# A change to a kernel

A Trainium2 kernel in raw Bass. Each change is traced through the code before it is run; then its result is given, and at the end why.

## The inputs

From the reference program:

~~~python
D_MODEL = 1024
BATCH = 1
SEQ = 512
DEPTH = 2
DEC_BATCH = 1
DEC_SEQ = 64
PAST_LEN = 1024
CHUNK = 64
N_PREV_CHUNKS = 8
N_BAND = N_PREV_CHUNKS + 1
BAND_ROWS = N_PREV_CHUNKS * CHUNK
D_MIX = D_MODEL
HEADS_A = 8
HEAD_DIM_A = 64
WIDTH_A = HEADS_A * HEAD_DIM_A
HEADS_R = 4
HEAD_DIM_R = 128
WIDTH_R = HEADS_R * HEAD_DIM_R
N_PROJ = 3 * WIDTH_A + 4 * WIDTH_R
REL_CLIP = 2 * CHUNK
D_FF = -(-8 * D_MODEL // (3 * 256)) * 256
ROPE_BASE = 10000.0
RMS_EPS = 1e-6
GN_EPS = 1e-5
NEG_INF = -1e30
kernel_name = "hybrid_band_attn_retention_stream_step"
_drawn_inputs = setup_inputs
def setup_inputs(seed: int = 0) -> dict:
    key = jax.random.key(seed)
    ks = jax.random.split(key, 16)
    a_rows = min(BAND_ROWS, PAST_LEN)
    nrm = lambda k, shape, s: jax.random.normal(k, shape, jnp.float32) * s
    return {
        "x_prompt": nrm(ks[0], (BATCH, SEQ, D_MODEL), 1.0),
        "x_sample": nrm(ks[1], (DEC_BATCH, DEC_SEQ, D_MODEL), 1.0),
        "cache_a_k": nrm(ks[2], (DEPTH, DEC_BATCH, a_rows, HEADS_A, HEAD_DIM_A), 1.0),
        "cache_a_v": nrm(ks[3], (DEPTH, DEC_BATCH, a_rows, HEADS_A, HEAD_DIM_A), 1.0),
        "state_ret": nrm(ks[4], (DEPTH, DEC_BATCH, HEADS_R, HEAD_DIM_R, HEAD_DIM_R), 0.5),
        "norm_mix": 1.0 + nrm(ks[5], (DEPTH, D_MODEL), 0.02),
        "w_in": nrm(ks[6], (DEPTH, D_MODEL, N_PROJ), D_MODEL ** -0.5),
        "q_norm": 1.0 + nrm(ks[7], (DEPTH, HEAD_DIM_A), 0.02),
        "k_norm": 1.0 + nrm(ks[8], (DEPTH, HEAD_DIM_A), 0.02),
        "rel_table": nrm(ks[9], (DEPTH, HEADS_A, 2 * REL_CLIP + 1), 0.1),
        "ret_norm": 1.0 + nrm(ks[10], (DEPTH, WIDTH_R), 0.02),
        "w_out": nrm(ks[11], (DEPTH, D_MIX, D_MODEL), D_MIX ** -0.5),
        "norm_ffn": 1.0 + nrm(ks[12], (DEPTH, D_MODEL), 0.02),
        "w_gate": nrm(ks[13], (DEPTH, D_MODEL, D_FF), D_MODEL ** -0.5),
        "w_up": nrm(ks[14], (DEPTH, D_MODEL, D_FF), D_MODEL ** -0.5),
        "w_down": nrm(ks[15], (DEPTH, D_FF, D_MODEL), D_FF ** -0.5),
    }
def setup_inputs(seed=0):
    import zlib
    import numpy as np
    out = dict(_drawn_inputs(seed))
    spreads = {}
    factors = {'q_norm': 8.0,
     'k_norm': 2.693,
     'rel_table': 4.834,
     'ret_norm': 4.476,
     'norm_ffn': 2.759,
     'cache_a_k': 8.0,
     'cache_a_v': 8.0}
    for name, (base, spread) in spreads.items():
        noise = np.random.default_rng([zlib.crc32(name.encode()), seed]).standard_normal(out[name].shape)
        drawn = base * np.exp(spread * noise) if base else spread * noise
        out[name] = __import__('jax').numpy.asarray(drawn.astype(out[name].dtype))
    for name, factor in factors.items():
        out[name] = (out[name] * factor).astype(out[name].dtype)
    return out
~~~

## The kernel

This version passes the check below. Parts that the changes do not touch are left out, as marked.

~~~python
import concourse.bass as bass
from concourse import mybir
from contextlib import ExitStack
F32 = mybir.dt.float32
F32R = mybir.dt.float32r
ALU = mybir.AluOpType
ACT = mybir.ActivationFunctionType
P = 128
DEPTH = 2
D = 1024
KD = D // P
SEQ, DEC = 512, 64
TOK = SEQ + DEC
HALF = TOK // 2
QT = SEQ // P
TT = QT + 1
HA, DA = 8, 64
HR, DR = 4, 128
WA, WR = HA * DA, HR * DR
# ... lines 20 to 23 left out
FT = DFF // P // GROUPS
U_IN = (3 * WA + 4 * WR) // P
U_OUT = D // P
U_LAYER = U_IN + U_OUT + GROUPS * U_OUT
KH = KD // 2
SEVEN = 7
G_PROD = SEVEN * FT
RING = 2
# ... lines 32 to 34 left out
EV = RING + KD
# ... lines 36 to 50 left out
def tok(t):
    return slice(t * P, t * P + rows(t))
# ... lines 53 to 60 left out
def build(nc, x_prompt, x_sample, cache_k, cache_v, state_in, norm_mix, w_in, q_norm, k_norm, rel_table,
# ... lines 62 to 64 left out
    with ctx:
        ROW = TOK * 4
        base = (nc.sbuf_base + 31) // 32 * 32
        A_X = base
        A_MIX = A_X + KD * ROW
        A_SH = A_MIX + 2 * KD * ROW
        A_W = A_SH + 2 * KD * ROW + 2 * FT * ROW
        UNIT = FT * P * 4
        A_ATT = A_W + 3 * RING * UNIT
# ... lines 74 to 76 left out
        def place(name, shape, dt, at):
            return nc.alloc_sbuf_tensor_at(name, shape, dt, offset=at)
        nc.alloc_sbuf_tensor("arena", [P, (A_MISC - base) // 4], F32)
        x = place("x", [P, KD, TOK], F32, A_X)
        mix = place("mix", [P, KD, 2, TOK], F32R, A_MIX)
        qk = place("qk", [P, 2 * WA // P, TOK], F32, A_SH)
# ... lines 83 to 87 left out
        vt = place("vt", [P, 4, TOK], F32, A_SH + 12 * ROW)
        qk_ret = place("qk_ret", [P, 8, TOK], F32, A_SH + 16 * ROW)
        A_T = A_SH + 24 * ROW
        va = place("va", [P, TT, WA], F32, A_T)
# ... lines 92 to 117 left out
        assert A_FIRST + 2 * KD * P * 4 <= A_ACT + 2 * FT * ROW
        mix_sq = qk_ret
        next_sq = place("next_sq", [P, KD, TOK], F32, A_SH)
        SLOT = KH * P * 4
        A_HI = A_W + 4 * SLOT
        A_LO = A_HI + 6 * SLOT
        A_RAW2 = A_MIX + 2 * KD * ROW - 4 * SLOT
        assert A_LO + 6 * SLOT <= A_ATT and 3 * KH * 2 * HROW <= 2 * KD * ROW - 4 * SLOT
# ... lines 126 to 131 stand in the diff
        lo_down = [place(f"lo_down{i}", [P, FT, P], F32R, A_LO + DOWN_AT * i) for i in range(RING)]
        pair_raw = [place(f"pair_raw{i}", [P, 2, 2, KH * P], F32, at) for i, at in enumerate((A_W, A_RAW2))]
        first_raw = place("first_raw", [P, 2, 2, KH * P], F32, A_FIRST)
        A_PAIR = A_ATT + 4 * SLOT
        FACTORS = ("S2", "S1", "A11", "A12", "S3", "S4")
        f_hi = {name: place(f"hi_{name}", [P, KH, P], F32R, A_HI + SLOT * i) for i, name in enumerate(FACTORS)}
        f_lo = {name: place(f"lo_{name}", [P, KH, P], F32R, A_LO + SLOT * i) for i, name in enumerate(FACTORS)}
        f_hi["A22"] = place("hi_A22", [P, KH, P], F32R, A_PAIR)
        f_lo["A22"] = place("lo_A22", [P, KH, P], F32R, A_PAIR + SLOT)
        w_sum = {name: place(f"sum_{name}", [P, KH * P], F32, at) for name, at in (
            ("S1", A_STRIP), ("S2", A_STRIP + SLOT), ("S3", A_PAIR + 2 * SLOT), ("S4", A_PAIR + 3 * SLOT))}
# ... lines 143 to 151 left out
        sc = place("sc", [P, RING, 2, SEQ], F32, A_ATT)
        pt = place("pt", [P, RING, 2, SEQ], F32, A_ATT + RING * 2 * SEQ * 4)
        work = place("work", [P, 3, TOK], F32, A_ATT)
        swap = place("swap", [P, TOK], F32, A_ATT + RING * 2 * SEQ * 4)
        p_ret = place("p_ret", [P, RING, TOK], F32, A_ATT)
        qd = place("qd", [P, RING, TOK - P], F32, A_ATT + RING * TOK * 4)
# ... lines 158 to 163 stand in the diff
        pt_c = place("pt_c", [P, 2, SEQ], F32, A_HI + 2 * SLOT)
        pt_dec = place("pt_dec", [P, SEQ], F32, A_PT + 4 * W_A * 4)
        pt_own = place("pt_own", [P, P], F32, A_LO + 2 * SLOT + 2 * W_A * 4)
        assert 4 * W_A + SEQ <= 2 * RING * SEQ and 2 * SEQ * 4 <= 2 * SLOT and (2 * W_A + P) * 4 <= 2 * SLOT
        sc_dec = sc.rearrange("p r a b -> p r (a b)")
        strip_odd = place("strip_odd", [P, 2, STRIP], F32, A_STRIP)
        strips = (strip_even, strip_odd)
        att = [place(f"att{p}", [P, 2, TOK], F32R, at) for p, at in enumerate((A_T, A_T + 2 * ROW, A_S2, A_STRIP))]
        assert 2 * 2 * ROW <= TT * WA * 4 and 2 * ROW <= RING * STRIP * 4
# ... lines 173 to 178 left out
        inv = sb("inv", [P, TT])
# ... lines 180 to 188 left out
        ps = ctx.enter_context(nc.psum_tensor("ps", [P, 8, 512], F32))
        def sem(name):
            return ctx.enter_context(nc.semaphore(name))
        raw_loaded = [sem(f"raw_loaded{s}") for s in range(RING)]
        hi_done, lo_done, w_used, evacuated = sem("hi_done"), sem("lo_done"), sem("w_used"), sem("evacuated")
# ... lines 194 to 199 left out
        h_hi, h_lo, sq_done, sq_sum = sem("h_hi"), sem("h_lo"), sem("sq_done"), sem("sq_sum")
        half_ps, half_out = sem("half_ps"), sem("half_out")
        rms_stat, rms_root, rms_inv, rms_bcast, rms_row = (sem(n) for n in (
# ... lines 203 to 205 left out
        qk_stat, qk_root, qk_inv, qk_hi, qk_lo, qk_bcast, qk_normed = (sem(n) for n in (
            "qk_stat", "qk_root", "qk_inv", "qk_hi", "qk_lo", "qk_bcast", "qk_normed"))
        ret_ready, tok_ps, tok_evac, g_silu = (sem(n) for n in ("ret_ready", "tok_ps", "tok_evac", "g_silu"))
# ... lines 209 to 216 left out
        qbd_zero, qbd_ready, spread_in_sb, spread_set = sem("qbd_zero"), sem("qbd_ready"), sem("spread_in_sb"), sem("spread_set")
# ... lines 218 to 233 left out
        passed = {e.engine: sem(f"passed_{i}") for i, e in enumerate((nc.gpsimd, nc.scalar, nc.vector, nc.tensor, nc.sync))}
        y_ps, y_out = sem("y_ps"), sem("y_out")
        y_copied = [sem(f"y_copied{i}") for i in range(2)]
        y_last = sem("y_last")
        att_moved = sem("att_moved")
        rows_set = sem("rows_set")
        last_ps, last_x, qk_gains_in = sem("last_ps"), sem("last_x"), sem("qk_gains_in")
# ... lines 241 to 246 stand in the diff
        cos, sin = cst[:, C_COS:C_COS + SEQ], cst[:, C_SIN:C_SIN + SEQ]
        def dense(s):
            return ps[:, 2 * s:2 * s + 2, 0:HALF]
        def halves(ap):
            return ap.rearrange("p (a b) -> p a b", a=2)
        def head_rows(h):
            return slice(DA * (h % 2), DA * (h % 2) + DA)
        def x_count(l, which):
            return U_LAYER * l + (RING if which == 0 else U_IN + EV)
        def wait_apart(eng, *waits):
            for semaphore, count in waits:
                eng.wait_ge(semaphore, count)
            eng.sem_inc(passed[eng.engine], 1)
# ... lines 260 to 265 stand in the diff
        OPERAND.update({name: (sums_b, i) for i, name in enumerate(("T2", "T3", "T4"))})
        FIRST_PAIRS = (("A11", "S1", "A12", "S2", "S4", "S3"), ("A11", "S1", "S2", "A12", "S4", "S3"))
        STEPS = ("A11", "A22", "S2", "S1", "A12", "S3", "S4")
        FACTOR_OF = {"A11": "B11", "A12": "B21", "A22": "T4", "S1": "T1", "S2": "T2", "S3": "T3", "S4": "B22"}
        class Pair:
            def __init__(self, i, off, g):
# ... lines 272 to 296 left out
        ITEMS_A = [(p, tiles) for p in range(PAIRS) for tiles in TILES_A]
        NA = len(ITEMS_A)
        STEPS_A = NA + 2
        FIRST_HALF = 3 * WA // P
# ... lines 301 to 304 left out
        assert FIRST_R == 2 * (UNITS_H - HR)
        NORM_ORDER = [j + 4 * i for j in range(4) for i in range(2)]
        def probs_home(p, tiles):
            return {0: pt_a[p % 2], 2: pt_b, 3: pt_c, QT: pt_dec}[tiles[0]]
        def ahead(k):
            return k % IA == 1 and IA < k < NA
        def opening(k):
            return ahead(k + 1)
        def score_bank(k):
            return 6 if ahead(k) else 2
        def keys_of(tiles):
# ... lines 316 to 322 stand in the diff
            return i % 2 if i < FIRST_R else 6 + i % 2
        def prompt_rows(ap, n):
            dims = [list(d) for d in ap.ap]
            return bass.AP(tensor=ap.tensor, offset=ap.offset, ap=[dims[0], [0, n]] + dims[1:])
        SPARE = HALF
        CUT = 3 * P
# ... lines 329 to 332 left out
        def ret_tok(t):
            return tok(t) if t < QT else LATE
        def tok_rows(group, t):
            return P if group == 2 else rows(t)
        @block.sync
        def _(sp):
            sp.dma_start(cst[:, C_ID:C_ID + P], const[:, C_ID:C_ID + P]).then_inc(ident_in, 16)
            def load(slot, n, src, dst, also=0):
                sp.wait_ge(hi_done, n + 1 + also)
                sp.wait_ge(lo_done, n + 1 + also)
                sp.dma_start(dst[slot][:], src).then_inc(raw_loaded[slot], 16)
            def load_in(l, c, s, also=0):
                load(s, U_LAYER * l + c + s,
                     w_in[l].rearrange("(k p) n -> p k n", p=P)[:, :, bass.ds((c + s) * P, P)], raw_of, also)
            for s in range(KD // 2):
                c = slice(2 * P * s, 2 * P * s + 2 * P)
                sp.dma_start(stage[:, 0:QT, c], x_prompt[0].rearrange("(t p) d -> p t d", p=P)[:, :, c]).then_inc(x_in[s], 16)
                if s == 0:
                    load_in(0, 0, 0, also=1)
                if s:
                    sp.dma_start(stage[0:DEC, QT, c], x_sample[0][:, c]).then_inc(x_rest_in[s - 1], 16)
            for l in range(DEPTH):
# ... lines 355 to 361 stand in the diff
                sp.wait_ge(tok_evac, 3 * TT * l + TT)
                sp.dma_start(nv_prompt[l, 0].rearrange("(t p) h d -> p t (h d)", p=P), va[:, 0:QT, :]).then_inc(va_out, 16)
                sp.dma_start(nv_sample[l, 0].rearrange("p h d -> p (h d)"), va[0:DEC, QT, :]).then_inc(va_out, 16)
                with sp.Fori(VALUES_AT // 2, U_IN // 2) as c2:
                    c = 2 * c2
                    for s in range(2):
                        load_in(l, c, s)
                def load_out(c, s):
                    load(s, U_LAYER * l + FIRST_OUT + c + s,
                         w_out[l].rearrange("(k p) n -> p k n", p=P)[:, :, bass.ds((c + s) * P, P)], raw_of)
# ... lines 372 to 374 left out
                wait_apart(sp, (evacuated, U_LAYER * l + U_IN + EV + 1))
                wait_apart(sp, (att_moved, 16 * PAIRS * (l + 1)))
# ... lines 377 to 383 left out
                for g in range(GROUPS):
# ... lines 385 to 392 left out
                    def load_next(n):
                        old = n.prev().prev()
                        wait_apart(sp, (f_lo_done, made + n.prev().at("A22") + 1))
                        wait_apart(sp, (w_summed, summed + old.count(4, 4)))
                        for i, w in enumerate((w_gate, w_up)):
                            load_pair(n, i, w)
                    if g:
                        wait_apart(sp, (lo_done, before + U_OUT))
                        for i, w in enumerate((w_gate, w_up)):
                            load_pair(Pair(0, 0, g), i, w)
                    if g == 0:
                        wait_apart(sp, (w_used, before + U_OUT))
                    else:
                        wait_apart(sp, (lo_done, before + U_OUT - 1))
# ... lines 407 to 421 left out
                    for s in range(2):
                        wait_apart(sp, (f_lo_done, made + (LAST.at("A22") if s == 0 else G_PROD - 1) + 1))
                        wait_apart(sp, (w_summed, summed + 4 * (FT - 1 + s)))
# ... lines 425 to 429 left out
            for c in range(KD - 1):
                cols = slice(P * c, P * c + P)
                sp.wait_ge(y_copied[0], c + 1)
                sp.dma_start(y_tok[:, :, cols], stage[:, 0:QT, cols]).then_inc(y_out, 16)
                sp.wait_ge(y_copied[1], c + 1)
                sp.dma_start(y_sample[0][:, cols], stage[0:DEC, QT, cols]).then_inc(y_out, 16)
            cols = slice(P * KD - P, P * KD)
            sp.wait_ge(y_copied[0], KD)
            sp.dma_start(y_tok[:, 2:QT, cols], stage[:, 2:QT, cols]).then_inc(y_out, 16)
            sp.wait_ge(y_copied[1], KD)
            sp.dma_start(y_sample[0][:, cols], stage[0:DEC, QT, cols]).then_inc(y_out, 16)
            sp.wait_ge(y_last, 1)
            sp.dma_start(y_prompt[0][0:P, cols], stage[:, 0, cols]).then_inc(y_out, 16)
            sp.wait_ge(y_out, 16 * (2 * KD + 2))
            sp.wait_ge(ka_out, 32 * DEPTH)
            sp.wait_ge(va_out, 32 * DEPTH)
            for s in range(RING):
                sp.wait_ge(st_stored[s], 2 * 16 * HR // RING * DEPTH)
        @block.gpsimd
        def _(pool):
            pool.dma_start(work[0:DEPTH * HA, 2, 0:2 * REL + 1], rel_table.rearrange("l h r -> (l h) r")).then_inc(rel_in, 16)
            at = DEPTH * (KD + WR // P)
            for src in (q_norm, k_norm):
                for half in range(2):
                    pool.dma_start(gain_rows[at:at + DEPTH, DA * half:DA * half + DA], src).then_inc(qk_gains_in, 16)
# ... lines 455 to 460 left out
            for l in range(DEPTH):
# ... lines 462 to 481 left out
                wait_apart(pool, (w_used, U_LAYER * l + RING + 1))
# ... lines 483 to 489 left out
                wait_apart(pool, (qk_normed, 8 * l + 8))
# ... lines 491 to 495 left out
                wait_apart(pool, (tok_evac, 3 * TT * l + 2 * TT))
# ... lines 497 to 504 left out
                for h in range(HR):
                    if h == HR - 1:
                        wait_apart(pool, (w_used, U_LAYER * l + U_IN + RING))
                        wait_apart(pool, (ot_lo, PAIRS * l + PAIRS))
                        for p in range(PAIRS):
                            pool.dma_start(mix[:, p, :, :], att[p][:]).then_inc(att_moved, 16)
# ... lines 511 to 514 left out
        def _(eng):
            def hi(slot, count, n, dst, src):
                eng.wait_ge(raw_loaded[slot], count)
                eng.wait_ge(w_used, n + 1)
                nc.scalar.activation(dst[slot][:], src[slot][:], ACT.Copy).then_inc(hi_done, 1)
            def norm_in(l, which, dst, k):
                eng.wait_ge(evacuated, x_count(l, which) + k + 1)
                nc.scalar.activation(dst[:, k, 0, :], x[:, k, :], ACT.Copy,
                                     scale=gain[:, which * KD + k:which * KD + k + 1]).then_inc(h_hi, 1)
            def square_in(l, which, sq, k):
                eng.wait_ge(evacuated, x_count(l, which) + k + 1)
# ... lines 526 to 532 left out
            def tok_copy(l, group, dst, t):
                eng.wait_ge(tok_ps, 3 * TT * l + TT * group + tok_order(group).index(t) + 1)
                r = tok_rows(group, t)
                nc.scalar.activation(dst[0:r, t, :], ps[0:r, tok_bank(group, t), :], ACT.Copy).then_inc(tok_evac, 1)
# ... lines 537 to 546 left out
            for k in range(KD):
                eng.wait_ge(x_ps, k + 1)
                nc.scalar.activation(x[:, k, HEAD:TOK], ps[:, 5 + 2 * (k % 2), 0:TOK - HEAD], ACT.Copy).then_inc(x_tail, 1)
# ... lines 550 to 558 left out
            for l in range(DEPTH):
# ... lines 560 to 564 left out
                for n in range(8):
                    if n >= 3:
                        unit_hi(n + 1)
                    eng.wait_ge(evacuated, U_LAYER * l + n + EV + 1)
                    nc.scalar.activation(mix_sq[:, n, :], qk[:, n, :], ACT.Square).then_inc(sq_done, 1)
# ... lines 570 to 573 left out
                nc.scalar.activation(qk_root_col[:, 0:SEQ], ps[:, 6, :], ACT.Sqrt, scale=1.0 / DA,
                                     bias=cst[:, C_EPS:C_EPS + 1])
                nc.scalar.activation(qk_root_col[:, SEQ:TOK], ps[:, 7, 0:DEC], ACT.Sqrt, scale=1.0 / DA,
                                     bias=cst[:, C_EPS:C_EPS + 1]).then_inc(qk_root, 1)
                unit_hi(11)
                unit_hi(12)
                eng.wait_ge(spread_in_sb, 16 * l + 16)
                nc.scalar.activation(spread_r[:], spread[:], ACT.Copy).then_inc(spread_set, 1)
                eng.wait_ge(qk_inv, l + 1)
                nc.scalar.activation(qk_hi_row[:], qk_col, ACT.Copy).then_inc(qk_hi, 1)
# ... lines 584 to 595 stand in the diff
                def attn_out(p):
                    eng.wait_ge(pv_done, NA * l + IA * (p + 1))
                    nc.scalar.activation(q_rev[:, p, 0:SEQ].rearrange("p (t q) -> p t q", t=QT),
                                         backwards(ps[:, 6, :].rearrange("p (t q) -> p t q", t=QT), P), ACT.Copy)
                    nc.scalar.activation(q_rev[:, p, SEQ:TOK], backwards(ps[:, 7, 0:DEC], DEC), ACT.Copy).then_inc(ot_out, 1)
                def probs_out(k):
                    p, tiles = ITEMS_A[k]
                    eng.wait_ge(pt_ps, NA * l + k + 1)
                    homes = 2 if tiles[0] == 0 else 1
                    if p >= homes:
                        eng.wait_ge(pv_done, NA * l + IA * (p - homes + 1))
                    home = probs_home(p, tiles)
                    if tiles[0] < QT:
                        w = keys_of(tiles)[-1][1].stop
                        nc.scalar.activation(home[:, :, 0:w], ps[:, 4:6, 0:w], ACT.Copy).then_inc(pt_out, 1)
                    else:
                        nc.scalar.activation(home[:], ps[:, 4, :], ACT.Copy)
                        nc.scalar.activation(pt_own[0:DEC, :], ps[0:DEC, 5, 0:P], ACT.Copy).then_inc(pt_out, 1)
                def exponentials(k):
                    p, tiles = ITEMS_A[k]
# ... lines 616 to 645 left out
                def attn_hi(p):
                    eng.wait_ge(ot_out, HA // 2 * l + p + 1)
                    nc.scalar.activation(att[p][:, 0, :], q_rev[:, p, :], ACT.Copy).then_inc(ot_hi, 1)
                def ret_keys(h):
# ... lines 650 to 653 left out
                    nc.scalar.activation(kd_tok[:, h % 2, 0:QT, :], ps[:, 0, :].rearrange("p (t n) -> p t n", t=QT), ACT.Copy,
                                         scale=cst[:, c:c + 1])
                    nc.scalar.activation(kd_tok[:, h % 2, QT, :], ps[:, 1, 0:P], ACT.Copy,
                                         scale=cst[:, c + HR:c + HR + 1]).then_inc(kd_evac, 1)
                def group_normalise(h):
# ... lines 659 to 661 left out
                    for t in range(TT):
                        last = nc.scalar.activation(o_tok[:, h % 2, t, :], ret_tile(t), ACT.Identity,
                                                    scale=gni[:, t:t + 1], bias=gnb[:, t:t + 1])
# ... lines 665 to 670 left out
                def gate_silu_of(h):
                    eng.wait_ge(evacuated, U_LAYER * l + U_IN - HR + h + EV + 1)
                    nc.scalar.activation(gate[:, h, :], gate[:, h, :], ACT.Silu).then_inc(g_silu, 1)
                def ret_hi(h):
                    eng.wait_ge(w_used, U_LAYER * l + U_IN + RING)
                    eng.wait_ge(or_done, HR * l + h + 1)
                    nc.scalar.activation(mix[:, 4 + h, 0, :], gate[:, h, :], ACT.Copy).then_inc(or_hi, 1)
# ... lines 678 to 706 left out
                def operand_last_hi():
                    c = KD - 1
                    eng.wait_ge(gains_set, 1)
                    eng.wait_ge(evacuated, x_count(l, 1) + c + 1)
                    nc.scalar.activation(sums_a[:, 1:3, c - KH, 0, :], halves(x[:, c, :]), ACT.Copy,
                                         scale=gain[:, KD + c:KD + c + 1]).then_inc(b_hi, 1)
                def operand_last():
                    c = KD - 1
                    eng.wait_ge(gains_set, 1)
                    eng.wait_ge(evacuated, x_count(l, 1) + c + 1)
                    eng.wait_ge(b_lo, (KD + 4) * l + c - 1)
                    nc.scalar.activation(h_f[:, h_row(c), :], x[:, c, :], ACT.Copy, scale=gain[:, KD + c:KD + c + 1]).then_inc(h_set, 1)
# ... lines 719 to 726 left out
                def square_late(c):
                    eng.wait_ge(evacuated, x_count(l, 1) + c + 1)
# ... lines 729 to 731 left out
                def rms_rows(l):
                    eng.wait_ge(rms_bcast, 2 * l + 2)
                    nc.scalar.activation(row_f[:, 0:SEQ], ps[:, 7, :], ACT.Copy)
                    nc.scalar.activation(row_f[:, SEQ:TOK], ps[:, 6, P:P + DEC], ACT.Copy).then_inc(rms_row, 1)
                def sum_hi(t, some, count):
                    eng.wait_ge(t_set, 2 * KH * l + count)
                    nc.scalar.activation(sums_b[:, t, some, 0, :], t_f[:, 1 + t, some, :], ACT.Copy).then_inc(b_hi, 1)
                def factor_hi(g, n, name, free=None):
# ... lines 740 to 747 left out
                    nc.scalar.activation(f_hi[name].rearrange("p k n -> p (k n)"), src, ACT.Copy).then_inc(f_hi_done, 1)
# ... lines 749 to 753 left out
                for c in range(U_OUT):
# ... lines 755 to 758 left out
                    if c == U_OUT - 1:
                        eng.wait_ge(w_used, U_LAYER * l + FIRST_DOWN + RING)
# ... lines 761 to 767 left out
                for g in range(GROUPS):
# ... lines 769 to 771 left out
                    def product_1(n):
# ... lines 773 to 775 left out
                        nc.scalar.activation(p1_f[:, n.par, :], ps[:, BANK_1, 0:HALF], ACT.Copy).then_inc(p1_out, 1)
                    def corner_11(n):
# ... lines 778 to 780 left out
                        nc.scalar.activation(work[:, 0, 0:HALF], ps[:, BANK_1, 0:HALF], ACT.Copy).then_inc(c11_out, 1)
# ... lines 782 to 784 left out
                    def act_high(n):
                        wait_apart(eng, (act_f, nth + n.count(1, 1)))
                        nc.scalar.activation(act[:, bass.ds(n.count(1, 0), 1), 0, :].rearrange("p a b -> p (a b)"), work[:, 2, :],
                                             ACT.Copy).then_inc(act_hi, 1)
# ... lines 789 to 847 left out
                    def y_copy(c):
                        b, cols = 4 + 2 * (c % 2), slice(P * c, P * c + P)
                        eng.wait_ge(y_ps, c + 1)
                        nc.scalar.activation(stage[:, 0:QT, cols], ps[:, b, :].rearrange("p (t n) -> p t n", t=QT),
                                             ACT.Copy).then_inc(y_copied[0], 1)
                        nc.scalar.activation(stage[0:DEC, QT, cols], ps[0:DEC, b + 1, 0:P], ACT.Copy).then_inc(y_copied[1], 1)
# ... lines 854 to 867 left out
                    else:
                        cols = slice(P * KD - P, P * KD)
                        eng.wait_ge(y_rest_ps, 1)
                        nc.scalar.activation(stage[:, 0:2, cols], ps[:, 1, 0:2 * P].rearrange("p (t n) -> p t n", t=2),
                                             ACT.Copy).then_inc(y_rest_copied, 1)
                        eng.wait_ge(y_ps, KD)
                        nc.scalar.activation(stage[:, 2:QT, cols], ps[:, 6, 0:2 * P].rearrange("p (t n) -> p t n", t=2),
                                             ACT.Copy).then_inc(y_copied[0], 1)
                        nc.scalar.activation(stage[0:DEC, QT, cols], ps[0:DEC, 7, 0:P], ACT.Copy).then_inc(y_copied[1], 1)
# ... lines 877 to 879 left out
        def _(dve):
            def lo(slot, n, dst, src, high):
                dve.wait_ge(hi_done, n + RING + 1)
                nc.vector.tensor_tensor(dst[slot][:], src[slot][:], high[slot][:].bitcast(F32), ALU.subtract).then_inc(lo_done, 1)
            def projected(n):
                dve.wait_ge(w_used, n + RING + 1)
            def scaled(n, s, dst):
                projected(n)
                nc.vector.tensor_tensor(halves(dst), dense(s), halves(row_f[:]), ALU.mult).then_inc(evacuated, 1)
            def norm_lo(l, which, dst, k):
                dve.wait_ge(h_hi, KD * l + k + 1)
                nc.vector.scalar_tensor_tensor(dst[:, k, 1, :], x[:, k, :], gain[:, which * KD + k:which * KD + k + 1],
                                               dst[:, k, 0, :].bitcast(F32), ALU.mult, ALU.subtract).then_inc(h_lo, 1)
            def add_square(l, which, sq, k):
# ... lines 894 to 896 left out
                nc.vector.tensor_tensor(sq[:, 0, :], sq[:, 0, :], sq[:, k, :], ALU.add).then_inc(sq_sum, 1)
            def rms_invert(l, which):
                dve.wait_ge(rms_root, 2 * l + which + 1)
                nc.vector.reciprocal(inv[:, 0:QT], root[:, 0:QT])
                nc.vector.reciprocal(inv[0:DEC, QT:TT], root[0:DEC, QT:TT]).then_inc(rms_inv, 1)
# ... lines 902 to 906 left out
            dve.sem_inc(lo_done, RING)
            dve.sem_inc(evacuated, RING)
            nc.vector.memset(row_f[:], 0.0).then_inc(warm_set, 1)
            nc.vector.memset(inv[:], 0.0).then_inc(rows_set, 1)
# ... lines 911 to 914 left out
            def x_copy(k):
                dve.wait_ge(x_head, k + 1)
                nc.vector.tensor_copy(x[:, k, 0:HEAD], ps[:, 4 + 2 * (k % 2), 0:HEAD]).then_inc(evacuated, 1)
# ... lines 918 to 949 left out
            for l in range(DEPTH):
# ... lines 951 to 956 left out
                for n in range(2):
                    scaled(U_LAYER * l + n, n % 2, qk[:, n, :])
                projected(U_LAYER * l + 2)
                nc.vector.tensor_tensor(halves(qk[:, 2, :]), ps[:, 4:6, 0:HALF], halves(row_f[:]), ALU.mult).then_inc(evacuated, 1)
# ... lines 961 to 965 left out
                if l == 0:
                    bias_lines()
                for n in range(3, 12):
                    unit_lo(n + 1)
                    if n == 8:
                        dve.wait_ge(qk_stat, l + 1)
# ... lines 972 to 984 stand in the diff
                    bank = ps[:, half_bank(i), 0:HALF]
                    if half == 0:
                        dve.wait_ge(half_ps, UNITS_H * l + n - FIRST_HALF + 1)
                    else:
                        projected(U_LAYER * l + n)
                    out = evacuated if half else half_out
                    if n < FIRST_HALF + 8:
# ... lines 992 to 994 left out
                        nc.vector.tensor_tensor(dst, bank, rcos[:, c], ALU.mult)
                        swapped = swap[:, c] if i < PRE else vt[:, 0, c]
                        nc.vector.tensor_tensor(swapped[0:H, :], bank[H:P, :], rsin[H:P, c], ALU.mult)
                        nc.vector.tensor_tensor(swapped[H:P, :], bank[0:H, :], rsin[0:H, c], ALU.mult).then_inc(out, 1)
                        dve.wait_ge(*(out, U_LAYER * l + n + EV + 1) if half else (out, UNITS_H * l + n - FIRST_HALF + 1))
                        nc.vector.tensor_tensor(dst, dst, swapped, ALU.add).then_inc(ret_ready, 1)
                    else:
# ... lines 1002 to 1005 left out
                        nc.vector.tensor_tensor(dst, bank, row_f[:, c], ALU.mult).then_inc(out, 1)
                    if half == 0 and i >= PRE and low:
                        unit_lo(n + 1)
                def qk_normalise(i):
# ... lines 1010 to 1012 left out
                    if j < 4:
                        in_pairs = "p (h t q) -> p h t q"
                        tiles = q_rev[:, j, 0:SEQ].rearrange(in_pairs, h=2, q=P)
# ... lines 1016 to 1023 left out
                    last.then_inc(qk_normed, 1)
# ... lines 1025 to 1038 left out
                dve.wait_ge(tok_ps, 3 * TT * l + TT)
                def decode_queries(p):
                    if p == 0:
                        dve.wait_ge(qbd_zero, l + 1)
                        dve.wait_ge(qk_normed, 8 * l + 8)
# ... lines 1044 to 1047 left out
                def add_bias(k):
                    p, tiles = ITEMS_A[k]
# ... lines 1050 to 1070 left out
                def scale_probs(k):
                    p, tiles = ITEMS_A[k]
# ... lines 1073 to 1154 left out
                def gated_lo(h):
                    dve.wait_ge(or_hi, HR * l + h + 1)
                    nc.vector.tensor_tensor(mix[:, 4 + h, 1, :], gate[:, h, :], mix[:, 4 + h, 0, :].bitcast(F32), ALU.subtract).then_inc(or_lo, 1)
                def states(h):
                    H = P // 2
                    dve.wait_ge(dec_st_ps, HR * l + h + 1)
                    nc.vector.scalar_tensor_tensor(st_tmp[:, 1, :], s_in[:, h, :], float(gamma(h) ** DEC), ps[:, 6, SPARE:SPARE + DR],
                                                   ALU.mult, ALU.add).then_inc(st_sum, 1)
# ... lines 1163 to 1203 left out
                def add_to_x(n, s, c):
                    projected(n)
                    xc = x[:, bass.ds(c, 1), :].rearrange("p o (a b) -> p (o a) b", a=2)
                    nc.vector.tensor_tensor(xc, dense(s), xc, ALU.add).then_inc(evacuated, 1)
                PARTS = KD + 4
                def operand(c):
                    dve.wait_ge(evacuated, x_count(l, 1) + c + 1)
# ... lines 1211 to 1245 left out
                def add_late_square(c):
# ... lines 1247 to 1249 left out
                    nc.vector.tensor_tensor(ffn_sq[:, 0, :], ffn_sq[:, 0, :], ffn_sq[:, 1 + c % 2, :], ALU.add).then_inc(sq_sum, 1)
# ... lines 1251 to 1301 left out
                for g in range(GROUPS):
# ... lines 1303 to 1358 left out
                    def add_scaled(n, s, c, count):
                        projected(n)
                        dve.wait_ge(evacuated, n + EV)
# ... lines 1362 to 1364 left out
                        nc.vector.tensor_tensor(xc, work[:, 1, :], xc, ALU.add).then_inc(evacuated, 1)
# ... lines 1366 to 1457 left out
                    def add_last_parts():
                        c, late, early = U_OUT - 1, slice(2 * P, TOK), slice(0, 2 * P)
                        dve.wait_ge(last_ps, 1)
                        dve.wait_ge(evacuated, U_LAYER * l + (FIRST_DOWN + U_OUT * g + c) + EV)
                        nc.vector.tensor_tensor(work[:, 1, late], ps[:, 2, 0:TOK - 2 * P], row_f[:, late], ALU.mult).then_inc(down_scaled, 1)
                        wait_apart(dve, (down_scaled, group_no(l, g) * U_OUT + c + 1))
                        nc.vector.tensor_tensor(x[:, c, late], work[:, 1, late], x[:, c, late], ALU.add).then_inc(last_x, 1)
# ... lines 1465 to 1469 left out
                        nc.vector.tensor_tensor(stage[:, 0:2, cols], ps[:, 4, 0:2 * P].rearrange("p (t n) -> p t n", t=2),
                                                stage[:, 0:2, cols], ALU.add).then_inc(y_last, 1)
# ... lines 1472 to 1487 left out
        def _(pe):
            PASSES = ((0, 0), (0, 1), (1, 0))
# ... lines 1490 to 1503 left out
            def unit(n, slot, nk, src, ready=None, bank=None, midway=None):
                pe.wait_ge(lo_done, n + RING + 1)
                if bank is None:
                    pe.wait_ge(evacuated, n + EV - 1)
                    bank = 2 * slot
# ... lines 1509 to 1518 left out
                last.then_inc(w_used, 1)
# ... lines 1520 to 1526 left out
            def rms_spread(l, which):
                pe.wait_ge(rms_inv, 2 * l + which + 1)
# ... lines 1529 to 1532 left out
            def to_tokens(l, group, tiles, some=range(TT)):
                for t in some:
                    before = [u for u in range(t) if tok_bank(group, u) == tok_bank(group, t)]
                    if before:
                        wait_apart(pe, (tok_evac, 3 * TT * l + TT * group + before[-1] + 1))
                    cols = ret_tok(t) if group == 2 else tok(t)
                    for j in range(4):
                        last = nc.tensor.transpose(ps[0:tok_rows(group, t), tok_bank(group, t), P * j:P * j + P], tiles[:, j, cols], ident)
                    last.then_inc(tok_ps, 1)
            pe.sem_inc(w_used, RING)
# ... lines 1543 to 1552 left out
            def x_tiles(k):
# ... lines 1554 to 1558 left out
                if k >= 2:
                    pe.wait_ge(evacuated, RING + k - 1)
# ... lines 1561 to 1576 left out
            pe.wait_ge(lo_done, RING + 1)
            for k in range(KD):
                pe.wait_ge(h_lo, k + 1)
# ... lines 1580 to 1582 left out
            last.then_inc(w_used, 1)
# ... lines 1584 to 1588 left out
            for l in range(DEPTH):
                def in_unit(n, slot, ready=None):
                    unit(U_LAYER * l + n, slot, KD, mix, ready)
                def mix_ready(k):
                    pe.wait_ge(h_lo, KD * l + k + 1)
                def in_units(a, b):
                    with pe.Fori(a // 2, b // 2) as n2:
                        n = 2 * n2
                        for s in range(2):
                            in_unit(n + s, s)
                if l:
                    in_unit(0, 0, mix_ready)
                in_unit(1, 1)
                rms_sums(l, 0, next_sq if l else mix_sq)
# ... lines 1603 to 1609 stand in the diff
                    for i in range(2):
                        for c in range(4):
                            out = ps[SELW * c:SELW * c + SELW, 6, :] if part.stop == SEQ else ps[SELW * c:SELW * c + SELW, 7, 0:DEC]
# ... lines 1613 to 1629 stand in the diff
                            last = nc.tensor.matmul(ps[:, half_bank(i), 0:HALF], weights(w, n % 2, KD)[:, k, :],
                                                    mix[:, k, part, HALF * half:HALF * half + HALF],
                                                    start=k == 0 and j == 0, stop=k == KD - 1 and j == 2)
                    last.then_inc(w_used if half else half_ps, 1)
                def spread_roots(i):
                    j, b = NORM_ORDER[i], 4 + 2 * (i % 2)
                    if i >= 2:
                        pe.wait_ge(qk_normed, 8 * l + i - 1)
                    w, cut = spread_r[:, P * j:P * j + P], 2 * P if j < 4 else HALF
                    nc.tensor.matmul(ps[:, b, 0:cut], w, qk_part[:, 0:cut], start=True, stop=True)
                    last = nc.tensor.matmul(ps[:, b + 1, 0:TOK - cut], w, qk_part[:, cut:TOK], start=True, stop=True)
                    last.then_inc(qk_bcast, 1)
                for i in range(PRE):
# ... lines 1643 to 1655 stand in the diff
                        spread_roots(2 * i - 1)
                def cache_keys(p):
                    pe.wait_ge(kc_loaded, 16 * PAIRS * l + 16 * (p + 1))
                    if p:
                        pe.wait_ge(s_ps, NA * l + IA * p)
                        pe.wait_ge(ot_out, PAIRS * l + p)
# ... lines 1662 to 1664 left out
                def scores(k):
                    p, tiles = ITEMS_A[k]
                    keys = qk[:, 4 + p, :]
# ... lines 1668 to 1688 left out
                def probs(k):
                    p, tiles = ITEMS_A[k]
# ... lines 1691 to 1703 left out
                def values(k):
                    p, tiles = ITEMS_A[k]
# ... lines 1706 to 1731 left out
                pe.wait_ge(evacuated, U_LAYER * l + FIRST_HALF + EV)
                pe.wait_ge(qk_normed, 8 * l + 2)
                for k in range(STEPS_A):
# ... lines 1735 to 1737 left out
                    if k == 1:
                        pe.wait_ge(tok_evac, 3 * TT * l + TT + 1)
# ... lines 1740 to 1746 left out
                    if k == 0:
                        pe.wait_ge(qk_normed, 8 * l + 8)
                        pe.wait_ge(evacuated, U_LAYER * l + FIRST_HALF + (PRE - 1) // 2 + EV + 1)
                        to_tokens(l, 1, qk[:, 4:8, :], tok_order(1))
                    if k == 1:
                        pe.wait_ge(tok_evac, 3 * TT * l + 2 * TT)
# ... lines 1753 to 1768 left out
                def ret_scores(h):
                    if h:
                        pe.wait_ge(decayed, HR * l + h)
                        pe.wait_ge(evacuated, U_LAYER * l + U_IN - HR + h + EV)
# ... lines 1773 to 1809 left out
                pe.wait_ge(evacuated, U_LAYER * l + U_IN - HR + EV)
# ... lines 1811 to 1818 left out
                for h in range(HR):
# ... lines 1820 to 1823 left out
                    else:
                        pe.wait_ge(tok_evac, 3 * TT * l + 3 * TT - 1)
                    half_unit(FIRST_R + 2 * h)
                    if h == 0:
                        pe.wait_ge(tok_evac, 3 * TT * l + 3 * TT)
# ... lines 1829 to 1840 left out
                pe.wait_ge(evacuated, U_LAYER * l + U_IN + EV)
                pe.wait_ge(lo_done, U_LAYER * l + FIRST_OUT + RING + 1)
# ... lines 1843 to 1847 left out
                pe.wait_ge(lo_done, U_LAYER * l + FIRST_OUT + RING + 2)
# ... lines 1849 to 1851 left out
                passes(6, 0, KD - 1, KD, mix).then_inc(w_used, 1)
                for k in range(KH, KD):
                    last = passes(2, 1, k, KD, mix)
                last.then_inc(w_used, 1)
# ... lines 1856 to 1863 left out
                for g in range(GROUPS):
# ... lines 1865 to 1868 left out
                    def product(n, name, index, bank, start, *waits):
# ... lines 1870 to 1879 left out
                    def first_product(name, bank, start, *waits):
                        if g == 0:
                            waits += ((b_lo, PARTS * l + NEEDS[name]),)
                        product(Pair(0, 0, g), name, FIRST_PAIRS[g].index(name), bank, start, *waits)
# ... lines 1884 to 1900 left out
                    def steps(n, after_first=False):
                        old, bank = n.prev(), BANK_6[n.par]
# ... lines 1903 to 1905 left out
                        product(n, "S2", n.at("S2"), bank, True, *waits)
# ... lines 1907 to 1977 left out
def tables():
    import numpy as np
    half = DR // 2
    inv = (np.float32(10000.0) ** (-np.arange(half, dtype=np.float32) / np.float32(half))).astype(np.float32)
# ... lines 1982 to 1988 left out
    scale = DR ** -0.5
# ... lines 1990 to 2032 left out
~~~

## The check

Each version is built for the chip and then run in the instruction-level simulator with its race detector on. The run must end, and the outputs must be finite and agree with the reference within bounds. A version can fail by a data race, a semaphore race, a deadlock, NaN or inf, wrong values, a read of memory that it has not written, or a refusal by the build. The simulator fills memory that was never written with NaN and refuses most reads of bytes that still belong to an earlier tile.

## Change 1, to the kernel above

~~~diff
--- before.py
+++ after.py
@@ -126,6 +126,9 @@
         raw_of = [place(f"raw_of{i}", [P, KD, P], F32, A_W + 2 * SLOT * i) for i in range(RING)]
         hi_of = [place(f"hi_of{i}", [P, KD, P], F32R, A_HI + 4 * SLOT * i) for i in range(RING)]
         lo_of = [place(f"lo_of{i}", [P, KD, P], F32R, A_LO + 4 * SLOT * i) for i in range(RING)]
+        def wide(tiles):
+            return [t.rearrange("p (a b) n -> p a (b n)", a=2) for t in tiles]
+        raw_val, hi_val, lo_val = wide(raw_of), wide(hi_of), wide(lo_of)
         DOWN_AT = 6 * SLOT - UNIT
         raw_down = [place(f"raw_down{i}", [P, FT, P], F32, at) for i, at in enumerate((A_RAW2, A_W))]
         hi_down = [place(f"hi_down{i}", [P, FT, P], F32R, A_HI + DOWN_AT * i) for i in range(RING)]
@@ -158,6 +161,8 @@
         o_tok = place("o_tok", [P, RING, TT, P], F32, A_ATT + RING * 2 * SEQ * 4)
         s_run = place("s_run", [P, RING, QT - 1, DR], F32, A_ATT + RING * 2 * SEQ * 4 + RING * TT * P * 4)
         assert RING * (2 * TOK - P) <= RING * 2 * SEQ and RING * (TT * P + (QT - 1) * DR) <= RING * 2 * SEQ
+        smp = place("smp", [P, KD, 2 * DEC], F32R, A_ATT + RING * 2 * SEQ * 4 + SEQ * 8)
+        assert RING * 2 * SEQ * 4 >= SEQ * 8 + KD * 2 * DEC * 4 and TOK * 4 <= SEQ * 8
         A_PT, W_A = A_ATT + RING * 2 * SEQ * 4, 3 * P
         pt_a = [place(f"pt_a{i}", [P, 2, W_A], F32, at) for i, at in enumerate((A_PT + 2 * W_A * 4, A_LO + 2 * SLOT))]
         pt_b = place("pt_b", [P, 2, W_A], F32, A_PT)
@@ -241,6 +246,7 @@
         y_rest_ps, y_rest_copied = sem("y_rest_ps"), sem("y_rest_copied")
         mix_gains_in, mix_gains_ps, mix_gains_set, rest_set, x_sample_in, x_head = (sem(n) for n in (
             "mix_gains_in", "mix_gains_ps", "mix_gains_set", "rest_set", "x_sample_in", "x_head"))
+        smp_set = sem("smp_set")
         x_rest_in = [sem(f"x_rest_in{s}") for s in range(1, KD // 2)]
         block = ctx.enter_context(nc.Block())
         ident = cst[:, C_ID:C_ID + P]
@@ -260,6 +266,8 @@
         FIRST_COLS = 2 * P
         FIRST_OUT = U_IN
         VALUES_AT = 3 * WA // P + 8
+        FIRST_VAL = 2 * WA // P
+        VAL_UNITS = WA // P
         FIRST_DOWN = U_IN + U_OUT
         BANK_1, BANK_5, BANK_6 = 4, 5, (3, 0)
         OPERAND = {name: (sums_a, i) for i, name in enumerate(("B11", "B21", "B22", "T1"))}
@@ -316,7 +324,7 @@
             at = [sum(P * (u + 1) for u in tiles[0:i]) for i in range(len(tiles) + 1)]
             return [(t, slice(at[i], at[i + 1])) for i, t in enumerate(tiles)]
         def tok_bank(group, t):
-            return (4 + t % 4, (4, 5, 6, 7, 1)[t], (4, 5, 3, 6, 4)[t])[group]
+            return ((4, 5, 2, 3, 1)[t], (4, 5, 6, 7, 1)[t], (4, 5, 3, 6, 4)[t])[group]
         def tok_order(group):
             return (QT,) + tuple(range(QT)) if group == 1 else tuple(range(TT))
         def half_bank(i):
@@ -355,7 +363,14 @@
                 if l:
                     load_in(l, 0, 0, also=1)
                 load_in(l, 0, 1)
-                with sp.Fori(1, VALUES_AT // 2) as c2:
+                with sp.Fori(1, FIRST_VAL // 2) as c2:
+                    c = 2 * c2
+                    for s in range(2):
+                        load_in(l, c, s)
+                for j in range(VAL_UNITS):
+                    load(j % 2, U_LAYER * l + FIRST_VAL + j,
+                         w_in[l].rearrange("(k p) n -> p k n", p=P)[:, 2 * j:2 * j + 2, 2 * WA:3 * WA], raw_val)
+                with sp.Fori((FIRST_VAL + VAL_UNITS) // 2, VALUES_AT // 2) as c2:
                     c = 2 * c2
                     for s in range(2):
                         load_in(l, c, s)
@@ -584,12 +599,15 @@
                 def half_unit(i):
                     if i % 2 == 0:
                         unit_hi(FIRST_HALF + i // 2 + 1)
+                eng.wait_ge(spread_set, l + 1)
+                eng.wait_ge(rms_inv, 2 * l + 1)
+                for t in range(QT):
+                    eng.wait_ge(tok_ps, 3 * TT * l + t + 1)
+                    nc.scalar.activation(va[:, t, :], ps[:, tok_bank(0, t), :], ACT.Copy, scale=inv[:, t:t + 1]).then_inc(tok_evac, 1)
+                eng.wait_ge(tok_ps, 3 * TT * l + TT)
+                nc.scalar.activation(va[0:DEC, QT, :], vt[0:DEC, 3, 0:WA], ACT.Copy, scale=inv[0:DEC, QT:TT]).then_inc(tok_evac, 1)
                 for i in range(PRE):
                     half_unit(i)
-                    if i == 1:
-                        eng.wait_ge(spread_set, l + 1)
-                        for t in range(TT):
-                            tok_copy(l, 0, va, t)
                 def cache_keys(p):
                     eng.wait_ge(kct_ps, HA // 2 * l + p + 1)
                     nc.scalar.activation(kc_t[:], ps[:, 7, :], ACT.Copy).then_inc(kct_evac, 1)
@@ -972,13 +990,23 @@
                     if n == 10:
                         dve.wait_ge(qk_root, l + 1)
                         nc.vector.reciprocal(qk_col, qk_root_col).then_inc(qk_inv, 1)
-                    scaled(U_LAYER * l + n, n % 2, qk[:, n, :] if n < 8 else vt[:, n - 8, :])
+                    if n == FIRST_VAL - 3:
+                        dve.wait_ge(h_hi, KD * l + KD)
+                        dve.wait_ge(h_lo, KD * l + KD)
+                        nc.vector.tensor_copy(smp.rearrange("p k (a b) -> p k a b", a=2), mix[:, :, :, SEQ:TOK].bitcast(F32)).then_inc(smp_set, 1)
+                    if n < FIRST_VAL:
+                        scaled(U_LAYER * l + n, n % 2, qk[:, n, :])
                 dve.wait_ge(qk_hi, l + 1)
                 nc.vector.tensor_scalar(qk_masked_row, qk_hi_row[:].bitcast(F32), cst[:, C_MASK + 1:C_MASK + 2], None,
                                         ALU.mult).then_inc(qk_masked, 1)
                 dve.wait_ge(qk_masked, l + 1)
                 nc.vector.scalar_tensor_tensor(qk_part[:], qk_col, cst[:, C_MASK:C_MASK + 1], qk_masked_row,
                                                ALU.mult, ALU.add).then_inc(qk_lo, 1)
+                projected(U_LAYER * l + FIRST_VAL + VAL_UNITS - 1)
+                low_part, bank = vt[0:DEC, 3, 0:WA], ps[:, tok_bank(0, QT), :]
+                nc.vector.tensor_copy(low_part, bank[DEC:P, :]).then_inc(evacuated, VAL_UNITS)
+                dve.wait_ge(evacuated, U_LAYER * l + FIRST_VAL + VAL_UNITS + EV)
+                nc.vector.tensor_tensor(low_part, low_part, bank[0:DEC, :], ALU.add).then_inc(tok_ps, 1)
                 def half_unit(i, low=True):
                     n, half = FIRST_HALF + i // 2, i % 2
                     c = slice(HALF * half, HALF * half + HALF)
@@ -1603,7 +1631,29 @@
                 unit(U_LAYER * l + 2, 0, KD, mix, bank=4, midway=lambda: rms_spread(l, 0))
                 in_unit(3, 1)
                 in_units(4, 8)
-                in_unit(8, 0)
+                def value_unit(j):
+                    n, slot = FIRST_VAL + j, j % 2
+                    pe.wait_ge(lo_done, U_LAYER * l + n + RING + 1)
+                    if j == 0:
+                        pe.wait_ge(evacuated, U_LAYER * l + n - 2 + EV + 1)
+                        pe.wait_ge(smp_set, l + 1)
+                    for kk in range(2):
+                        k = 2 * j + kk
+                        for t in range(QT):
+                            if k == 0 and tok_bank(0, t) == 2:
+                                pe.wait_ge(evacuated, U_LAYER * l + n - 1 + EV + 1)
+                            for i, (w, part) in enumerate(PASSES):
+                                last = nc.tensor.matmul(ps[:, tok_bank(0, t), :], mix[:, k, part, tok(t)], (hi_val, lo_val)[w][slot][:, kk, :],
+                                                        start=k == 0 and i == 0, stop=k == KD - 1 and i == 2)
+                            if k == KD - 1:
+                                last.then_inc(tok_ps, 1)
+                        bank = tok_bank(0, QT)
+                        nc.tensor.matmul(ps[:, bank, :], smp[:, k, :], hi_val[slot][:, kk, :],
+                                         start=k == 0, stop=k == KD - 1, skip_group_check=True)
+                        last = nc.tensor.matmul(ps[0:DEC, bank, :], smp[:, k, 0:DEC], lo_val[slot][:, kk, :],
+                                                start=False, stop=k == KD - 1, skip_group_check=True)
+                    last.then_inc(w_used, 1)
+                value_unit(0)
                 pe.wait_ge(const_in, 16)
                 pe.wait_ge(sq_done, 3 * KD * l + 2 * KD)
                 for part in (slice(0, SEQ), slice(SEQ, TOK)):
@@ -1613,17 +1663,17 @@
                             last = nc.tensor.matmul(out, cst[:, C_SEL + SELW * i:C_SEL + SELW * i + SELW],
                                                     mix_sq[:, c + 4 * i, part], start=i == 0, stop=i == 1)
                 last.then_inc(qk_stat, 1)
-                in_unit(9, 1)
-                in_units(10, 12)
+                for j in range(1, VAL_UNITS):
+                    value_unit(j)
                 def half_unit(i):
                     n, half = FIRST_HALF + i // 2, i % 2
                     if half == 0:
                         pe.wait_ge(lo_done, U_LAYER * l + n + RING + 1)
-                    if i < 2:
-                        pe.wait_ge(evacuated, U_LAYER * l + n - 2 + EV + 1)
-                    elif half == 0:
+                    if i == 1:
+                        pe.wait_ge(tok_ps, 3 * TT * l + TT)
+                    elif i and half == 0:
                         pe.wait_ge(half_out, UNITS_H * l + n - FIRST_HALF)
-                    else:
+                    elif i:
                         pe.wait_ge(evacuated, U_LAYER * l + n - 1 + EV + 1)
                     for k in range(KD):
                         for j, (w, part) in enumerate(PASSES):
@@ -1643,13 +1693,10 @@
                     half_unit(i)
                     if i == 0:
                         pe.wait_ge(qk_lo, l + 1)
+                        pe.wait_ge(tok_evac, 3 * TT * l + 2)
                         spread_roots(0)
                         spread_roots(1)
-                    elif i == 1:
-                        pe.wait_ge(evacuated, U_LAYER * l + 11 + EV + 1)
-                        pe.wait_ge(qk_normed, 8 * l + 2)
-                        to_tokens(l, 0, vt)
-                    elif i <= 4:
+                    elif 2 <= i <= 4:
                         if i == 2:
                             pe.wait_ge(tok_evac, 3 * TT * l + TT)
                         spread_roots(2 * i - 2)
~~~

### Trace

1. Hunks in order.
 - `wide` views `raw_val/hi_val/lo_val`: weight slots seen as [P, 2, 512].
 - `smp`: F32R [P, 8, 128] in the attention scratch.
 - Semaphore `smp_set`; constants FIRST_VAL = 1024/128 = 8, VAL_UNITS = 4.
 - `tok_bank(0, t)` becomes (4, 5, 2, 3, 1).
 - Sync: units 8..11 load k-rows 2j, 2j+1 by columns 1024..1535.
 - Scalar: `va` is filled from PSUM with scale `inv`; the decode rows come from `vt`.
 - Vector: the `smp` copy at n = 5; `scaled` only for n < 8; then the decode-row sum, `evacuated` by 4 and `tok_ps` by 1.
 - PE: `value_unit` replaces units 8..11; waits of `half_unit` change; `to_tokens(l, 0, vt)` goes.

2. Loads. `Fori(1, 4)` gives c = 2, 4, 6, so units 2..7; the Python loop gives units 8..11; `Fori(6, 10)` gives 12..19 (VALUES_AT = 20). The counts equal the former `Fori(1, 10)`. Slot j % 2 matches the unit parity. Shapes: [P, 8, 128] rearranged by a = 2 is [P, 2, 512], and the source slice is also [P, 2, 512]. The `hi` and `lo` conversions use the flat `_of` tiles, elementwise on the same bytes. Closed.

3. Does the sum cover all of K? Unit j handles k = 2j and 2j+1, so j = 0..3 covers 0..7. `start` is at k = 0, i = 0, once for each bank; `stop` is at k = 7. The stationary `mix[:, k, part, tok(t)]` has 128 columns and the moving operand 512, one bank of fp32. The output is tokens by value columns, the layout of `va`. The factor formerly given by `row_f` now comes per token as `scale=inv[:, t:t+1]`, after `rms_inv` reaches 2l+1, the count that `rms_invert(l, 0)` gives. Closed.

4. Decode rows. `smp` columns 0..63 are high parts and 64..127 low parts. The 128-column matmul puts hi·W_hi in partitions 0..63 and lo·W_hi in 64..127 of bank 1; the second adds hi·W_lo to 0..63. `start` at k = 0 covers all four quadrants, so no bit is stale. Copying `bank[DEC:P, :]` to `low_part` and adding `bank[0:DEC, :]` gives the three products. Each Vector instruction has one PSUM input. The copy from partitions 64..127 to 0..63 is the shape of the existing `swapped[0:H, :]` from `bank[H:P, :]`. Closed.

5. Bank hand-over. Units 6 and 7 use banks 0,1 and 2,3. `value_unit(0)` waits `evacuated` ≥ U·l + 6 + EV + 1, the count left by unit 6, so banks 4, 5 (unit 2) and 1 are free. Before t = 2 it waits for unit 7, which frees 2 and 3. `qk_stat` between value units uses 6 and 7 only, so open groups in the other banks keep their bits; the Trainium skill on PSUM limits a clear to one bank's quadrants.

6. Release of those banks. `spread_roots(0)` writes 4 and 5: `tok_evac` ≥ 15l + 2 covers t = 0 and 1. `half_unit(0)` writes bank 0, free since unit 6. `half_unit(1)` writes bank 1: its `tok_ps` ≥ 15l + 5 follows both Vector reads of bank 1. i = 2 waits `half_out` 1 of the layer; i = 3 waits unit 12. Banks 2 and 3 are next covered by `tok_evac` ≥ 15l + TT at i = 2. Closed.

7. Counting. `tok_ps` now has two producers: PE raises it four times at k = 7, Vector once. Can they pass each other? Vector first waits `projected(... 11)`, on the last PE matmul of unit 11, after the four. PE raises `tok_ps` next in `to_tokens(l, 1, ...)`, after `half_unit(1)` waited for all five. So no order is open.
 `evacuated` rises by 4 at once, only by Vector, from 8+EV to 12+EV, equal to the following wait `FIRST_VAL + VAL_UNITS + EV`. No printed wait between asks for 9..11. Is an increment of 4 on a compute instruction legal? The Trainium skill's key constraints say compute semaphores increment by 1; the printed `dve.sem_inc(lo_done, RING)` is a separate instruction, so it does not settle this. It remains a small build risk.

8. Deadlock, walked. Vector n = 5: `h_hi`, `h_lo` are whole before unit 0 finishes. n = 7: lo of unit 8, then unit 7 evacuated; PE runs `value_unit(0)`, then `qk_stat`, whose squares need only units 0..7. Vector n = 8: lo 9, then the `qk_stat` wait. n = 9: lo 10, whose high part needs unit 8 used, done. Scalar after `qk_root`: hi 11 needs unit 9, which needs lo 9 only; hi 12 needs unit 10. Vector n = 10 gives lo 11 and `qk_inv`; n = 11 gives lo 12. Unit 11 then finishes, and the decode sum follows `qk_lo`. PE `half_unit(0)` needs lo 12; `tok_evac` 2 needs only tiles 0 and 1. Scalar's last value copy needs Vector, which waits on nothing later of Scalar. No cycle.

9. Bytes of `smp`: A_ATT + 12288 to +16384. `swap` ends at +10496. `pt_a[0]` spans +11264 to +14336 and `pt_dec` starts at +14336; both are written after PE attention matmuls that follow the last `smp` read. `sum_S3` and `sum_S4` occupy precisely these bytes in the previous layer's FFN; the layer-1 copy comes behind that layer's products through `evacuated` and `h_hi`. `bias_lines` reads its table in `work`, which ends at +6912. Tiles placed in left-out lines cannot be judged.

10. `vt[0:64, 3, 0:512]` is read by Scalar after `tok_ps` 5, while the former Vector wait on `tok_ps` 5 also guarded later reuse of `vt`. Could Vector overwrite it too soon? `decode_queries` follows eight normalisations; from the third, `qk_bcast` comes from PE after `tok_evac` ≥ 15l + TT, so Scalar's read is complete. `vt[:, 0, c]` is another row and later. Closed.

11. `va` is written earlier: before, PE had waited `qk_normed` 2, hence `qk_lo`; now tiles 0..3 may be written while Vector still uses `qk_col` or `qk_masked_row`. `spread` remains guarded by `spread_set`. The addresses of the qk rows stand in left-out lines, so an overlap is not shown. The read of `inv` is safe: the next `rms_invert` follows attention, which follows `tok_evac`.

12. Weighing. Arithmetic, banks, counts and progress close. The riskiest new access is Scalar's read of `vt` by way of the two-producer `tok_ps`, closed by `projected(U_LAYER * l + FIRST_VAL + VAL_UNITS - 1)` and PE's `tok_ps` wait at i = 1. What remains is unseen aliasing with `va` (a race) and the increment of 4 (a build refusal). The forecast is a pass.

Verdict before the run: it passes the check (chance of passing: 77 in 100).

### Result

The version passed the check.

## Why change 1 passed

A near version read memory that it had not written, or went out of bounds:

~~~text
RuntimeError: Attempt to read data for sbuf tensor raw_of0_80 (id: 38) accessed memory that's potentially conflicting with
  - raw_val0_86 (line 78, 
~~~

From that version to this one:

~~~diff
--- before.py
+++ after.py
@@ -127,7 +127,7 @@
         hi_of = [place(f"hi_of{i}", [P, KD, P], F32R, A_HI + 4 * SLOT * i) for i in range(RING)]
         lo_of = [place(f"lo_of{i}", [P, KD, P], F32R, A_LO + 4 * SLOT * i) for i in range(RING)]
-        raw_val = [place(f"raw_val{i}", [P, 2, WA], F32, A_W + 2 * SLOT * i) for i in range(RING)]
-        hi_val = [place(f"hi_val{i}", [P, 2, WA], F32R, A_HI + 4 * SLOT * i) for i in range(RING)]
-        lo_val = [place(f"lo_val{i}", [P, 2, WA], F32R, A_LO + 4 * SLOT * i) for i in range(RING)]
+        def wide(tiles):
+            return [t.rearrange("p (a b) n -> p a (b n)", a=2) for t in tiles]
+        raw_val, hi_val, lo_val = wide(raw_of), wide(hi_of), wide(lo_of)
         DOWN_AT = 6 * SLOT - UNIT
         raw_down = [place(f"raw_down{i}", [P, FT, P], F32, at) for i, at in enumerate((A_RAW2, A_W))]
~~~

The easiest place to break was who owns the weight bytes. The sync queue loads units 8 to 11 through `raw_val`. The trace took the high and low conversions to go through the `_of` tiles, on left-out definitions of `unit_hi` and `unit_lo`. The message confirms this for the raw slot, as a read of `raw_of0`. `value_unit` on PE reads `hi_val` and `lo_val`.

In the near version `raw_val`, `hi_val` and `lo_val` were tensors of their own, placed at the same addresses as the `_of` tiles. A load into `raw_val0` left those bytes to that tensor, and the next read through `raw_of0` was refused: "potentially conflicting with - raw_val0_86". The message names this pair. The same mismatch for `hi_val` and `lo_val` is likely, not run.

Here `wide` returns `t.rearrange("p (a b) n -> p a (b n)", a=2)`, a view of the same tile. With a = 2 a [P, 8, 128] slot reads as [P, 2, 512], so bytes and owner agree on every path. The rule comes from the check and the message: the simulator refuses most reads of bytes that still belong to another tensor. The near version's bytes and offsets were the same, so the refusal is one of ownership in the simulator; the chip run of either version is not run.

The trace in hindsight. The forecast was right. Step 2 decided the point, but closed it with "elementwise on the same bytes". The near version shared those bytes too; what counts is that the view keeps the owner, which step 1's "views" had noted without testing it. Step 2 rested on left-out conversion calls.

The result settles for this build and simulator step 7's doubt about an increment of 4, and step 11's about `va` aliasing qk rows in left-out lines. It says nothing of the increment on the chip. Step 9 left out that `o_tok` (+8192 to +13312) and `s_run` (+13312 to +16384) also lie over `smp`; no race was reported.

To carry over. When a change gives an existing slot a second shape, check that the writer and every reader reach it through views of one tensor, since a second tensor placed at the same offset takes ownership of the bytes in this simulator once it is written.
